# Two-layer trunk with attention, S5, LRU and pooling mixers

A Trainium2 kernel in Tile, and a series of changes to it. Each change is traced through the code, then its result is given.

The kernel keeps activations as feature-by-token tiles of 128 partitions and 1032 columns and runs two layers, `mixer0` and `mixer1`, each followed by `ffn`. Dense products go through `mm3`, which takes each operand as a high and a low float32r part and accumulates three matmuls per 128-deep block in PSUM, mostly in column chunks of 344. `mixer0` joins attention over the prompt and over cached pages with an S5 recurrence done in four calls of `s5_batch`; `mixer1` joins four gated linear recurrences with four windowed poolings. Large tiles share the slots of tag "X" (nine) and tag "S" (20 in `mixer0`, 22 in `mixer1`), weights pass through two-slot pools, and PSUM tiles of tag "ps" through four. All ordering between engines comes from tracked dependencies on the tiles, and a tile waits for a slot until an earlier tile of its tag has been accessed for the last time.

## The inputs

The reference program's inputs, by name, type and shape:

~~~text
x_prompt: float32 [1, 1024, 1024]
x_sample: float32 [8, 1, 1024]
cache_k: float32 [1, 160, 128, 8, 64]
cache_v: float32 [1, 160, 128, 4, 128]
page_table: int32 [8, 16]
state_s5_re: float32 [1, 8, 32, 64]
state_s5_im: float32 [1, 8, 32, 64]
state_conv: float32 [1, 8, 3, 512]
state_lru: float32 [1, 8, 512]
state_pool: float32 [1, 8, 15, 512]
norm_mix: float32 [2, 1024]
norm_ffn: float32 [2, 1024]
norm_final: float32 [1024]
w_in_ab: float32 [1, 1024, 2048]
w_out_ab: float32 [1, 1024, 1024]
s5_a_re: float32 [1, 32, 64]
s5_a_im: float32 [1, 32, 64]
s5_log_dt: float32 [1, 32]
s5_b_re: float32 [1, 32, 64, 16]
s5_b_im: float32 [1, 32, 64, 16]
s5_c_re: float32 [1, 32, 16, 64]
s5_c_im: float32 [1, 32, 16, 64]
s5_d: float32 [1, 512]
s5_w_glu: float32 [1, 512, 512]
s5_b_glu: float32 [1, 512]
diff_lq1: float32 [1, 64]
diff_lk1: float32 [1, 64]
diff_lq2: float32 [1, 64]
diff_lk2: float32 [1, 64]
diff_subln: float32 [1, 128]
w_in_cd: float32 [1, 1024, 1536]
w_out_cd: float32 [1, 1024, 1024]
conv_w: float32 [1, 4, 512]
conv_b: float32 [1, 512]
lru_wa: float32 [1, 8, 64, 64]
lru_ba: float32 [1, 512]
lru_wx: float32 [1, 8, 64, 64]
lru_bx: float32 [1, 512]
lru_lambda: float32 [1, 512]
pool_w: float32 [1, 4, 128, 128]
pool_scale: float32 [1, 512]
ffn_w_gate: float32 [2, 1024, 2816]
ffn_w_up: float32 [2, 1024, 2816]
ffn_w_down: float32 [2, 2816, 1024]
~~~

## The kernel

This version passes the check below. Parts that the changes do not touch are left out, as marked.

~~~python
import math
from contextlib import ExitStack
import numpy as np
import concourse.bass as bass
from concourse import mybir
F32 = mybir.dt.float32
F32R = mybir.dt.float32r
BF16 = mybir.dt.bfloat16
I32 = mybir.dt.int32
AF = mybir.ActivationFunctionType
ALU = mybir.AluOpType
AX = mybir.AxisListType
PSUM = bass.MemoryType.PSUM
DRAM = bass.MemoryType.DRAM
SEQ = 1024
NS = 8
NT = SEQ + NS
C3 = [(0, 344), (344, 344), (688, 344)]
NPAGE = 16
NPOOL = 160
PAST = 2048
JC = 128
PI = math.pi
FFN_CHUNKS = [[0, 1, 2, 3], [4, 5, 6, 7], [8, 9, 10, 11], [12, 13, 14, 15], [16, 17, 18], [19, 20, 21]]
WINDOWS = (2, 4, 8, 16)
def wtile(w):
    k, m = w.shape
    return np.ascontiguousarray(
        w.reshape(k // 128, 128, m // 128, 128).transpose(2, 1, 0, 3).reshape(m // 128, 128, k)
    )
def pair(a):
    g = a.shape[0]
    return np.ascontiguousarray(a.reshape(g // 2, 128, -1).transpose(1, 0, 2).reshape(128, -1))
def prep(x_prompt, x_sample, cache_k, cache_v, page_table, state_s5_re, state_s5_im, state_conv,
# ... lines 35 to 39 left out
    A = {}
# ... lines 41 to 94 left out
    A["rope"] = np.ascontiguousarray(np.stack([np.concatenate([c, c, c, c]), np.concatenate([-s, s, -s, s])], 1)
                                     .reshape(128, 2 * NT))
    A["ident"] = np.eye(128, dtype=f)
    qi = np.arange(128)
    A["mask"] = np.where(qi[None, :] > qi[:, None], f(-1e30), f(0)).astype(f)
    r32 = np.arange(128) % 32
    A["rowc"] = np.ascontiguousarray(np.stack([((r32 < 8) & (r32 % 2 == 0)), ((r32 < 8) & (r32 % 2 == 1))], 1)
                                     .astype(f))
    sel = (np.arange(128)[:, None, None] // 32 + 4 * np.arange(2)[None, :, None]) == np.arange(NS)[None, None]
    A["selb"] = np.ascontiguousarray(sel.reshape(128, 16).astype(f))
    A["jrow"] = np.arange(JC, dtype=f).reshape(1, JC)
    cnt = np.stack([1.0 / np.minimum(np.arange(16) + 1, w) for w in WINDOWS], 0).astype(f)
    A["icnt"] = np.ascontiguousarray(np.broadcast_to(cnt[None], (128, 4, 16)).reshape(128, 64))
    return A
OUTS = {
    "y": (1024, NT),
# ... lines 111 to 139 left out
class Trunk:
    def __init__(self, tc, a):
        self.tc, self.nc, self.a = tc, tc.nc, a
    def run(self):
        with ExitStack() as es:
            def pool(name, bufs, **kw):
                return es.enter_context(self.tc.tile_pool(name=name, bufs=bufs, **kw))
            self.const = pool("const", 1)
            self.wst = pool("wst", 2)
            self.whl = pool("whl", 2)
            self.sm = pool("sm", 2)
            self.dram = pool("dram", 1, space=DRAM)
            self.X = pool("X", 9)
            self.ps = pool("ps", 4, space=PSUM)
            self.constants()
            for l in range(2):
                (self.mixer0 if l == 0 else self.mixer1)()
                self.ffn(l)
            self.final()
    def ctile(self, name, shape, dt=F32):
        return self.const.tile(shape, dt, tag=name, name=name)
    def cload(self, name, shape, src):
        t = self.ctile(name, shape)
        self.nc.sync.dma_start(t, src)
        return t
    def constants(self):
        nc, a = self.nc, self.a
        self.gains = self.cload("gains", [128, 40], a["gains"])
        self.ones = self.ctile("ones", [128, 128])
        nc.vector.memset(self.ones, 1.0)
        self.ident = self.cload("ident", [128, 128], a["ident"])
        self.cols = self.cload("cols", [128, 40], a["cols"])
        self.R = self.ctile("R", [128, NT])
    def split(self, src, H, L):
        nc = self.nc
        nc.scalar.copy(H, src)
        nc.vector.tensor_tensor(L, src, H.bitcast(F32), ALU.subtract)
    def loadw(self, ap, n=1024):
        nc = self.nc
        st = self.wst.tile([128, 1024], F32, tag="wst", name="wst")
        nc.sync.dma_start(st[:, :n], ap)
        H = self.whl.tile([128, 8, 128], F32R, tag="wh", name="wh")
        L = self.whl.tile([128, 8, 128], F32R, tag="wl", name="wl")
        sv = st.rearrange("p (k m) -> p k m", m=128)[:, : n // 128]
        self.split(sv, H[:, : n // 128], L[:, : n // 128])
        return H, L
    def mm3(self, p, WH, WL, XH, XL, first, last):
        mm = self.nc.tensor.matmul
        mm(p, WH, XH, start=first, stop=False)
        mm(p, WH, XL, start=False, stop=False)
        mm(p, WL, XH, start=False, stop=last)
    def pst(self, name="ps"):
        return self.ps.tile([128, 512], F32, tag="ps", name=name)
    def dense(self, WH, WL, ks, X, sl, n):
        p = self.pst("pd")
        for i, k in enumerate(ks):
            H, L = X[i]
            self.mm3(p[:, :n], WH[:, k], WL[:, k], H[:, sl], L[:, sl], i == 0, i == len(ks) - 1)
        return p[:, :n]
    def rstd(self, R, v, n):
        nc = self.nc
        s = self.sm.tile([128, 512], F32, tag="t1", name="nsq")
        q = self.sm.tile([128, 512], F32, tag="t2", name="nq")
        s, q = s[:, :n], q[:, :n]
        nc.scalar.activation(s, v, AF.Sqrt)
        nc.vector.reciprocal(R, s)
        nc.vector.tensor_tensor(q, R, R, ALU.mult)
        nc.vector.tensor_tensor(q, q, v, ALU.mult)
        nc.vector.tensor_scalar(q, q, -0.5, 1.5, ALU.mult, ALU.add)
        nc.vector.tensor_tensor(R, R, q, ALU.mult)
    def norm(self, xs, which, pool, tag, split=True):
        nc = self.nc
        out = []
        acc = pool.tile([128, NT], F32, tag=tag, name="acc")
        for m in range(8):
            g = self.gains[:, which * 8 + m: which * 8 + m + 1]
            if split:
                H = pool.tile([128, NT], F32R, tag=tag, name=f"xh{m}")
                L = pool.tile([128, NT], F32R, tag=tag, name=f"xl{m}")
                nc.scalar.activation(H, xs[m], AF.Copy, scale=g)
                nc.vector.scalar_tensor_tensor(L, xs[m], g, H.bitcast(F32), ALU.mult, ALU.subtract)
                out.append((H, L))
            if m == 0:
                nc.scalar.activation(acc, xs[m], AF.Square)
            else:
                sq = pool.tile([128, NT], F32, tag=tag, name="sq")
                nc.scalar.activation(sq, xs[m], AF.Square)
                nc.vector.tensor_tensor(acc, acc, sq, ALU.add)
        for o, n in C3:
            p = self.pst("pn")
            nc.tensor.matmul(p[:, :n], self.ones, acc[:, o:o + n], start=True, stop=True)
            v = self.sm.tile([128, 512], F32, tag="t3", name="nv")
            nc.vector.tensor_scalar(v[:, :n], p[:, :n], 1.0 / 1024, 1e-6, ALU.mult, ALU.add)
            self.rstd(self.R[:, o:o + n], v[:, :n], n)
        return out, acc
    def ffn(self, l):
        nc, a = self.nc, self.a
        with self.tc.tile_pool(name=f"F{l}", bufs=29) as S:
            X, _ = self.norm(self.xs, 2 * l + 1, S, "S")
            hid = {}
            def gate_up(j):
                GH, GL = self.loadw(a[f"w_g{l}"][j])
                UH, UL = self.loadw(a[f"w_up{l}"][j])
                H = S.tile([128, NT], F32R, tag="S", name="hh")
                L = S.tile([128, NT], F32R, tag="S", name="hl")
                hid[j] = (H, L)
                for o, n in C3:
# ... lines 247 to 249 left out
                    t1 = self.sm.tile([128, 512], F32, tag="t1", name="t1")[:, :n]
                    t2 = self.sm.tile([128, 512], F32, tag="t2", name="t2")[:, :n]
# ... lines 252 to 256 left out
            def down(ci):
# ... lines 258 to 261 left out
                for mp in range(4):
                    o0 = base + mp * 2 * nk * 128
                    WH, WL = self.loadw(a[f"w_d{l}"][:, o0:o0 + 2 * nk * 128], 2 * nk * 128)
# ... lines 265 to 278 left out
    def out_proj(self, ws, mix):
        nc = self.nc
        for m in range(8):
            WH, WL = self.loadw(ws[m])
            for o, n in C3:
                sl = slice(o, o + n)
                p = self.dense(WH, WL, range(8), mix, sl, n)
                x = self.xs[m]
                nc.vector.tensor_tensor(x[:, sl], p, x[:, sl], ALU.add)
    def final(self):
        nc, a = self.nc, self.a
        with self.tc.tile_pool(name="E", bufs=4) as S:
            self.norm(self.xs, 4, S, "S", split=False)
            for m in range(8):
                y = S.tile([128, NT], F32, tag="S", name="y")
                nc.vector.scalar_tensor_tensor(y, self.xs[m], self.gains[:, 32 + m:33 + m], self.R, ALU.mult, ALU.mult)
                nc.sync.dma_start(a["y"][m * 128:(m + 1) * 128, :], y)
    def spill_x(self):
        self.xd = self.dram.tile([1024, NT], F32, tag="xd", name="xd")
        for m in range(8):
            self.nc.sync.dma_start(self.xd[m * 128:(m + 1) * 128, :], self.xs[m])
    def load_x(self, src):
        self.xs = []
        for m in range(8):
            t = self.X.tile([128, NT], F32, tag="X", name=f"x{m}")
            self.nc.sync.dma_start(t, src[m * 128:(m + 1) * 128, :])
            self.xs.append(t)
    def mixer0(self):
        tc, nc, a = self.tc, self.nc, self.a
        with ExitStack() as es:
            def pool(name, bufs, **kw):
                return es.enter_context(tc.tile_pool(name=name, bufs=bufs, **kw))
            self.S = pool("S0", 20)
            self.kv = pool("kv", 8)
            self.c0 = pool("c0", 1)
            self.sc = pool("sc", 2, space=PSUM)
            self.page_dmas = []
            self.load_x(a["x"])
            X, acc = self.norm(self.xs, 0, self.S, "S")
            self.token_rstd(acc)
            self.attn_consts()
            self.s5_consts()
            self.proj_u(X)
            self.proj_qk(X)
            self.proj_v(X)
            for i in range(4):
                self.s5_batch(i)
            steps = self.sample_steps()
            self.attn_out = [self.X.tile([128, NT], F32, tag="X", name=f"at{h}") for h in range(4)]
            for h in range(4):
                for G in range(2):
                    for s in steps[(2 * h + G) * 5:(2 * h + G) * 5 + 5]:
                        s()
                    self.attn(h, G)
            s5o = self.glu()
            mix = list(s5o)
            for h in range(4):
                H = self.S.tile([128, NT], F32R, tag="S", name="mh")
                L = self.S.tile([128, NT], F32R, tag="S", name="ml")
                self.split(self.attn_out[h], H, L)
                mix.append((H, L))
            self.load_x(a["x"])
            self.out_proj(a["w_o0"], mix)
    def c0tile(self, name, shape, dt=F32):
        return self.c0.tile(shape, dt, tag=name, name=name)
    def token_rstd(self, acc):
        nc = self.nc
        p = self.pst("ptr")
        for t in range(9):
            n = 128 if t < 8 else NS
            nc.tensor.matmul(p[:n, t:t + 1], acc[:, t * 128:t * 128 + n], self.ones[:, 0:1], start=True, stop=True)
        v = self.c0tile("rtv", [128, 9])
        nc.vector.memset(v[:, 8:9], 1.0)
        self.rtok = self.c0tile("rtok", [128, 9])
        nc.vector.tensor_scalar(v[:, 0:8], p[:, 0:8], 1.0 / 1024, 1e-6, ALU.mult, ALU.add)
        nc.vector.tensor_scalar(v[:NS, 8:9], p[:NS, 8:9], 1.0 / 1024, 1e-6, ALU.mult, ALU.add)
        self.rstd(self.rtok, v, 9)
    def attn_consts(self):
        nc, a = self.nc, self.a
        rope = [self.X.tile([128, NT], F32, tag="X", name=f"rope{i}") for i in range(2)]
        for i in range(2):
            nc.sync.dma_start(rope[i], a["rope"][:, i * NT:(i + 1) * NT])
            nc.vector.tensor_tensor(rope[i], rope[i], self.R, ALU.mult)
        self.rope = rope
        l4 = self.c0tile("l4", [128, 256])
        nc.sync.dma_start(l4, a["lam4"].broadcast_to([128, 256]))
        pr = self.c0tile("lpr", [128, 2, 64])
        nc.vector.tensor_tensor(pr, l4[:, 0:128].rearrange("p (a b) -> p a b", a=2),
                                l4[:, 128:256].rearrange("p (a b) -> p a b", a=2), ALU.mult)
        sm = self.c0tile("lsm", [128, 2])
        nc.vector.tensor_reduce(sm, pr, AX.X, ALU.add)
        e = self.exp_small(sm, "le", [128, 2])
        lam = self.c0tile("lam", [128, 1])
        nc.vector.tensor_tensor(lam, e[:, 0:1], e[:, 1:2], ALU.subtract)
        nc.vector.tensor_scalar(lam, lam, 0.8 - 0.6 * math.exp(0.0), None, ALU.add)
        self.nlam = self.c0tile("nlam", [128, 1])
        nc.vector.tensor_scalar(self.nlam, lam, -1.0, None, ALU.mult)
        rc = self.c0tile("rowc", [128, 2])
        nc.sync.dma_start(rc, a["rowc"])
        self.rowc = self.c0tile("rowcoef", [128, 1])
        nc.vector.scalar_tensor_tensor(self.rowc, rc[:, 1:2], self.nlam, rc[:, 0:1], ALU.mult, ALU.add)
        self.subg = self.c0tile("subg", [128, 1])
        nc.sync.dma_start(self.subg, a["subln"])
        nc.vector.tensor_scalar(self.subg, self.subg, 1.0 - (0.8 - 0.6 * math.exp(0.0)), None, ALU.mult)
        mf = self.c0tile("maskf", [128, 128])
        nc.sync.dma_start(mf, a["mask"])
        self.maskb = self.c0tile("maskb", [128, 128], BF16)
        nc.vector.tensor_copy(self.maskb, mf)
        self.identb = self.c0tile("identb", [128, 128], BF16)
        nc.vector.tensor_copy(self.identb, self.ident)
        self.selb = self.c0tile("selb", [128, 2, NS])
        nc.sync.dma_start(self.selb, a["selb"].rearrange("p (g b) -> p g b", g=2))
        self.pt = self.c0tile("pt", [1, 128], I32)
        nc.sync.dma_start(self.pt, a["pt"])
    def exp_small(self, x, name, shape, pool=None):
        V = self.nc.vector
        tile = lambda n, dt=F32: (pool or self.c0).tile(shape, dt, tag=name + n, name=name + n)
        k, r, e, i = tile("k"), tile("r"), tile("e"), tile("i", I32)
        V.tensor_scalar(k, x, 1.0 / math.log(2.0), 12582912.0, ALU.mult, ALU.add)
        V.tensor_scalar(k, k, 12582912.0, None, ALU.subtract)
        V.tensor_scalar(k, k, -126.0, 127.0, ALU.max, ALU.min)
        hi = 0.693359375
        V.scalar_tensor_tensor(r, k, -hi, x, ALU.mult, ALU.add)
        V.scalar_tensor_tensor(r, k, hi - math.log(2.0), r, ALU.mult, ALU.add)
        V.tensor_scalar(e, r, 1.0 / 5040, 1.0 / 720, ALU.mult, ALU.add)
        for d in (120, 24, 6, 2, 1, 1):
            V.tensor_tensor(e, e, r, ALU.mult)
            V.tensor_scalar(e, e, 1.0 / d, None, ALU.add)
        V.tensor_scalar(k, k, 127.0, None, ALU.add)
        V.tensor_copy(i, k)
        V.tensor_scalar(i, i, 23, None, ALU.logical_shift_left)
        V.tensor_tensor(e, e, i.bitcast(F32), ALU.mult)
        return e
    def proj_u(self, X):
        nc, a = self.nc, self.a
        self.us = [self.dram.tile([128, NT], F32, tag=f"us{i}", name=f"us{i}") for i in range(4)]
        for i in range(4):
            WH, WL = self.loadw(a["w_u"][i])
            u = self.X.tile([128, NT], F32, tag="X", name="u")
            uv = u[:, 0:SEQ].rearrange("p (s j) -> p j s", j=JC)
            for o, n in C3:
                p = self.dense(WH, WL, range(8), X, slice(o, o + n), n)
                m = min(o + n, SEQ) - o
                nc.vector.tensor_tensor(uv[:, o // 8:(o + m) // 8, :], p[:, 0:m].rearrange("p (j s) -> p j s", s=8),
                                        self.R[:, o:o + m].rearrange("p (j s) -> p j s", s=8), ALU.mult)
                if m < n:
                    nc.vector.tensor_tensor(u[:, SEQ:NT], p[:, m:n], self.R[:, SEQ:NT], ALU.mult)
            nc.sync.dma_start(self.us[i], u)
    def proj_qk(self, X):
        nc, a = self.nc, self.a
        self.qd = [self.dram.tile([128, SEQ], F32, tag=f"qd{h}", name=f"qd{h}") for h in range(4)]
        self.kd = [self.dram.tile([128, SEQ], F32, tag=f"kd{h}", name=f"kd{h}") for h in range(4)]
# ... lines 431 to 433 left out
        for isk in range(2):
            for h in range(4):
                WH, WL = self.loadw(a["w_k" if isk else "w_q"][h])
                e = self.X.tile([128, NT], F32, tag="X", name="qe")
                es = self.X.tile([128, NT], F32, tag="X", name="qs")
# ... lines 439 to 456 left out
    def proj_v(self, X):
        nc, a = self.nc, self.a
        self.V = [self.S.tile([128, 2, 512], F32, tag="S", name=f"v{i}") for i in range(4)]
        self.vsam = self.c0tile("vsam", [NS, 512])
        for hf in range(2):
            W = [self.loadw(a["w_v"][2 * hf + i]) for i in range(2)]
            cs = slice(hf * 256, hf * 256 + 256)
            for t in range(9):
# ... lines 465 to 467 left out
                for k in range(8):
                    H, L = [w[:, 2 * (k % 4):2 * (k % 4) + 2].rearrange("p a b -> p (a b)") for w in W[k // 4]]
                    XH, XL = X[k]
# ... lines 471 to 479 left out
    def attn(self, h, G):
        nc = self.nc
        S = self.S
        if G == 0:
            self.qk = []
            for c in range(2):
                r = slice(c * 64, c * 64 + 64)
                kk = S.tile([128, SEQ], F32, tag="S", name="kk")
                qq = S.tile([128, SEQ], F32, tag="S", name="qq")
# ... lines 489 to 492 left out
                KH = S.tile([128, SEQ], F32R, tag="S", name="KH")
                KL = S.tile([128, SEQ], F32R, tag="S", name="KL")
                Q = S.tile([128, SEQ], F32R, tag="S", name="Q")
# ... lines 496 to 499 left out
        wT = [S.tile([128, 2, 512], F32, tag="S", name=f"wT{i}") for i in range(2 * G + 2)]
        for qi in range(4):
# ... lines 502 to 504 left out
            for c in range(2):
                Q, KH, KL = self.qk[c]
                ps = self.sc.tile([128, 1024], F32, tag="sc", name="sc")
# ... lines 508 to 515 left out
                mx = self.sm.tile([128, 1], F32, tag=f"mx{c}", name="mx")
                nc.vector.tensor_reduce(mx, ps[:, :nk], AX.X, ALU.max)
                nc.vector.tensor_scalar(mx, mx, -0.125, None, ALU.mult)
                p = S.tile([128, SEQ], F32, tag="S", name=f"P{c}")
                sm = self.sm.tile([128, 1], F32, tag=f"sm{c}", name="sm")
# ... lines 521 to 542 left out
    def subln(self, o, n, dst):
        nc = self.nc
        sq = self.sm.tile([128, 512], F32, tag="t1", name="osq")
        nc.scalar.activation(sq[:, :n], o[:, :n], AF.Square)
        p = self.pst("psn")
        nc.tensor.matmul(p[:, :n], self.ones, sq[:, :n], start=True, stop=True)
        v = self.sm.tile([128, 512], F32, tag="t3", name="ov")
        nc.vector.tensor_scalar(v[:, :n], p[:, :n], 1.0 / 128, 1e-5, ALU.mult, ALU.add)
        r = self.sm.tile([128, 512], F32, tag="t4", name="orr")
        self.rstd(r[:, :n], v[:, :n], n)
        nc.vector.scalar_tensor_tensor(dst, o[:, :n], self.subg, r[:, :n], ALU.mult, ALU.mult)
    def load_page(self, dst, src, i):
        nc = self.nc
        with ExitStack() as es:
            if len(self.page_dmas) >= 8:
                es.enter_context(self.tc.issue_after(self.page_dmas[-8].ins))
            r = nc.sync.value_load(self.pt[0:1, i:i + 1], min_val=0, max_val=NPOOL - 1)
        d = nc.sync.dma_start(dst, src[bass.ds(r, 1)].rearrange("o p n -> (o p) n"))
        self.page_dmas.append(d)
    def sample_steps(self):
# ... lines 563 to 565 left out
        def scores(g, ch):
            def f():
                if ch == 0:
                    st[g] = [self.S.tile([128, 1024], F32, tag="S", name=f"ss{g}") for _ in range(2)]
                    st[g, "n"] = self.c0tile(f"ssn{g}", [128, 1])
                p = self.pst("pss")
                kt = []
                for j in range(4):
                    t = self.kv.tile([128, 512], F32, tag="kv", name="kt")
# ... lines 575 to 591 left out
        def soft(g):
            def f():
# ... lines 594 to 610 left out
                wt = [self.S.tile([128, 8, 128], F32, tag="S", name="swT") for _ in range(2)]
# ... lines 612 to 624 left out
                st[g, "o"] = self.sc.tile([128, 1024], F32, tag="sc", name="so")
            return f
        def pv(g, c):
            def f():
# ... lines 629 to 631 left out
                for j in range(4):
                    t = self.kv.tile([128, 512], F32, tag="kv", name="vt")
# ... lines 634 to 643 left out
                o = self.sm.tile([128, 512], F32, tag="t1", name="so")
# ... lines 645 to 650 left out
                oT = self.sm.tile([128, 512], F32, tag="t2", name="oT")
# ... lines 652 to 656 left out
                if g == 1:
                    dst = self.sm.tile([128, 512], F32, tag="t4", name="sd")[:, 0:32]
# ... lines 659 to 677 left out
    def s5_consts(self):
        nc, a = self.nc, self.a
        T = self.c0tile
        V = nc.vector
# ... lines 682 to 684 left out
        bcs = self.X.tile([128, NT], F32, tag="X", name="s5bc")
# ... lines 686 to 690 left out
        nc.sync.dma_start(self.dsk, a["s5d"])
        step = self.exp_small(ldt, "stp", [128, 16])
        xr, xi = T("s5xr", [128, 16]), T("s5xi", [128, 16])
        V.tensor_tensor(xr, are, step, ALU.mult)
        V.tensor_tensor(xi, aim, step, ALU.mult)
        mag = self.exp_small(xr, "mag", [128, 16])
        k = T("s5k", [128, 16])
        V.tensor_scalar(k, xi, 1.0 / (2 * PI), 12582912.0, ALU.mult, ALU.add)
        V.tensor_scalar(k, k, 12582912.0, None, ALU.subtract)
        c1 = float(np.float32(6.28125))
        c2 = float(np.float32(2 * PI - 6.28125))
        c3 = float(np.float32(2 * PI - 6.28125 - float(np.float32(2 * PI - 6.28125))))
        for cc in (c1, c2, c3):
            V.scalar_tensor_tensor(xi, k, -cc, xi, ALU.mult, ALU.add)
# ... lines 705 to 710 left out
        t1, t2 = T("s5t1", [128, 16]), T("s5t2", [128, 16])
        def cmul(orr, oi, ar, ai, br, bi):
            V.tensor_tensor(t1, ar, br, ALU.mult)
            V.tensor_tensor(t2, ai, bi, ALU.mult)
            V.tensor_tensor(t1, t1, t2, ALU.subtract)
            V.tensor_tensor(t2, ar, bi, ALU.mult)
            V.tensor_tensor(oi, ai, br, ALU.mult)
            V.tensor_tensor(oi, oi, t2, ALU.add)
            V.tensor_copy(orr, t1)
# ... lines 720 to 722 left out
        V.memset(lp[:, 1, 0], 0.0)
        V.tensor_tensor(lp[:, 0, 1], mag, cs, ALU.mult)
        V.tensor_tensor(lp[:, 1, 1], mag, sn, ALU.mult)
        for n in range(2, 9):
            b, c = n // 2, n - n // 2
            cmul(lp[:, 0, n], lp[:, 1, n], lp[:, 0, b], lp[:, 1, b], lp[:, 0, c], lp[:, 1, c])
        x8 = T("s5x8", [128, 16])
        V.tensor_scalar(x8, xr, 8.0, None, ALU.mult)
        self.rho = self.exp_small(x8, "rho", [128, 16])
        tu, self.thi, self.tlo = T("s5tu", [128, 16]), T("s5thi", [128, 16]), T("s5tlo", [128, 16])
        V.tensor_scalar(tu, xi, 8 / (2 * PI), None, ALU.mult)
        V.tensor_scalar(k, tu, 12582912.0, 12582912.0, ALU.add, ALU.subtract)
        V.tensor_tensor(tu, tu, k, ALU.subtract)
        V.tensor_scalar(self.thi, tu, 3072.0, 3072.0, ALU.add, ALU.subtract)
        V.tensor_tensor(self.tlo, tu, self.thi, ALU.subtract)
        self.jrow = T("s5j", [128, JC])
        nc.sync.dma_start(self.jrow, a["jrow"].broadcast_to([128, JC]))
        fr, fi, den = T("s5fr", [128, 16]), T("s5fi", [128, 16]), T("s5den", [128, 16])
        nr = T("s5nr", [128, 16])
        V.tensor_scalar(nr, lp[:, 0, 1], 1.0, None, ALU.subtract)
        ni = lp[:, 1, 1]
        V.tensor_tensor(den, are, are, ALU.mult)
        V.tensor_tensor(t1, aim, aim, ALU.mult)
        V.tensor_tensor(den, den, t1, ALU.add)
        V.reciprocal(den, den)
        V.tensor_tensor(fr, nr, are, ALU.mult)
        V.tensor_tensor(t1, ni, aim, ALU.mult)
# ... lines 750 to 759 left out
        V.tensor_tensor(tb, bim, bc(fi), ALU.mult)
        V.tensor_tensor(self.bb[:, 0], self.bb[:, 0], tb, ALU.subtract)
        V.tensor_tensor(self.bb[:, 1], bre, bc(fi), ALU.mult)
        V.tensor_tensor(tb, bim, bc(fr), ALU.mult)
# ... lines 764 to 767 left out
        self.spo = T("s5spo", [128, 2, 16])
        self.sso = T("s5sso", [128, 2, 16, NS])
    def s5_batch(self, i):
        nc, a = self.nc, self.a
        V, G = nc.vector, nc.gpsimd
        i0 = 4 * i
        S = lambda shape, name, dt=F32: self.X.tile(shape, dt, tag="X", name=name)
        with self.tc.tile_pool(name=f"s5b{i}", bufs=1) as B:
            E = S([128, 2, 4, JC], "E")
            Er, Ei = E[:, 0], E[:, 1]
            tt = S([128, 4, 144], "tt")
            t = tt[:, :, 0:JC]
            sh = [128, 4, JC]
            jr = self.jrow.unsqueeze(1).broadcast_to(sh)
            V.tensor_tensor(Ei, self.thi[:, i0:i0 + 4].unsqueeze(2).broadcast_to(sh), jr, ALU.mult)
            V.tensor_scalar(t, Ei, 12582912.0, 12582912.0, ALU.add, ALU.subtract)
            V.tensor_tensor(Ei, Ei, t, ALU.subtract)
            V.tensor_tensor(t, self.tlo[:, i0:i0 + 4].unsqueeze(2).broadcast_to(sh), jr, ALU.mult)
            V.tensor_tensor(Ei, Ei, t, ALU.add)
            V.tensor_scalar(t, Ei, 12582912.0, 12582912.0, ALU.add, ALU.subtract)
            V.tensor_tensor(Ei, Ei, t, ALU.subtract)
            nc.scalar.activation(Er, Ei, AF.Sin, scale=PI)
            nc.scalar.activation(Ei, Ei, AF.Sin, scale=float(np.nextafter(np.float32(2 * PI), np.float32(0))))
            V.tensor_tensor(Er, Er, Er, ALU.mult)
            V.tensor_scalar(Er, Er, -2.0, 1.0, ALU.mult, ALU.add)
            lpr = self.lp[:, 0, :, i0:i0 + 4]
            lpi = self.lp[:, 1, :, i0:i0 + 4]
            CLr = S([128, 4, 9, 16], "CLr")
            CLi = S([128, 4, 9, 16], "CLi")
            tc_ = S([128, 4, 9, 16], "tc")
            sh = [128, 4, 9, 16]
            lr = lpr.rearrange("p n i -> p i n").unsqueeze(3).broadcast_to(sh)
            li = lpi.rearrange("p n i -> p i n").unsqueeze(3).broadcast_to(sh)
            cr = self.cc[:, 0, i0:i0 + 4].unsqueeze(2).broadcast_to(sh)
            ci = self.cc[:, 1, i0:i0 + 4].unsqueeze(2).broadcast_to(sh)
            TT = lambda o, x, y, op: V.tensor_tensor(o, x, y, op)
# ... lines 804 to 811 left out
            BL = S([128, 2, 4, 8, 16], "BL")
# ... lines 813 to 826 left out
            SU = S([128, 2, 4, 128], "SU")
            SU = [SU[:, r] for r in range(2)]
# ... lines 829 to 845 left out
            dd = B.tile([16, 8, 16], F32, name="dd")
# ... lines 847 to 849 left out
            TG = S([128, 8, 128], "TG")
# ... lines 851 to 853 left out
            U = S([128, 8, 144], "U")
# ... lines 855 to 877 left out
            ts_ = B.tile([128, 4, NS], F32, name="ts_")
            TT(so_r, lr1, hr, ALU.mult)
            TT(ts_, li1, hi, ALU.mult)
            TT(so_r, so_r, ts_, ALU.subtract)
            TT(so_r, so_r, Vb[0][:, :, 128:136], ALU.add)
            TT(so_i, lr1, hi, ALU.mult)
            TT(ts_, li1, hr, ALU.mult)
            TT(so_i, so_i, ts_, ALU.add)
            TT(so_i, so_i, Vb[1][:, :, 128:136], ALU.add)
            W = S([128, 2, 4, JC], "W")
            Wr, Wi = W[:, 0], W[:, 1]
            t = S([128, 4, 144], "tt")[:, :, 0:JC]
            vr, vi = Vb[0][:, :, 0:JC], Vb[1][:, :, 0:JC]
            TT(Wr, vr, Er, ALU.mult)
            TT(t, vi, Ei, ALU.mult)
            TT(Wr, Wr, t, ALU.add)
            TT(Wi, vi, Er, ALU.mult)
            TT(t, vr, Ei, ALU.mult)
            TT(Wi, Wi, t, ALU.subtract)
            rho = B.tile([128, 4, JC], F32, name="rho")
            V.tensor_copy(rho, self.rho[:, i0:i0 + 4].unsqueeze(2).broadcast_to([128, 4, JC]))
            V.memset(rho[:, :, 0:1], 0.0)
            Gt = S([128, 2, 4, JC], "Gt")
# ... lines 901 to 904 left out
            H = S([128, 2, 4, 137], "H")
            H = [H[:, r] for r in range(2)]
# ... lines 907 to 909 left out
            Hr, Hi = H[0][:, :, 9:137], H[1][:, :, 9:137]
            TT(Hr, Gr, Er, ALU.mult)
            TT(t, Gi, Ei, ALU.mult)
            TT(Hr, Hr, t, ALU.subtract)
            TT(Hi, Gi, Er, ALU.mult)
            TT(t, Gr, Ei, ALU.mult)
            TT(Hi, Hi, t, ALU.add)
            for r in range(2):
                V.tensor_copy(self.spo[:, r, i0:i0 + 4], H[r][:, :, 136])
            z = S([128, 8, 136], "z")
            zv = z.rearrange("p (q l) j -> p l q j", l=2)
            for gl in range(2):
                pr = slice(gl * 64, gl * 64 + 64)
                for q0 in (0, 2):
                    p = self.pst("py")
                    for x in range(2):
                        q = q0 + x
                        o = p[:, x * 136:x * 136 + 136]
                        nc.tensor.matmul(o, TG[:, 2 * q + gl], U[:, 2 * q + gl, 0:136], start=True, stop=False)
                        nc.tensor.matmul(o, CLr[pr, q, 1:9].rearrange("p n c -> p (n c)"), H[0][pr, q, 0:136],
                                         start=False, stop=False)
                        nc.tensor.matmul(o, CLi[pr, q, 1:9].rearrange("p n c -> p (n c)"), H[1][pr, q, 0:136],
                                         start=False, stop=True)
                    nc.scalar.activation(zv[:, gl, q0:q0 + 2], p[:, :272].rearrange("p (q j) -> p q j", j=136),
                                         AF.Gelu_apprx_tanh)
            if i == 0:
                self.zs = []
            zd = self.dram.tile([128, NT], F32, tag=f"zd{i}", name=f"zd{i}")
            self.zs.append(zd)
            for t_ in range(8):
                nc.sync.dma_start(zd[:, t_ * JC:(t_ + 1) * JC].rearrange("(g c) j -> c g j", c=16),
                                  z[16 * t_:16 * t_ + 16, :, 8:136])
            nc.sync.dma_start(zd[:, SEQ:NT].rearrange("(g c) j -> c g j", c=16), z[0:16, :, 0:8])
# ... lines 943 to 945 left out
    def glu(self):
        nc, a = self.nc, self.a
        zf, Z = [], []
        for i in range(4):
            z = self.X.tile([128, NT], F32, tag="X", name=f"z{i}")
            nc.sync.dma_start(z, self.zs[i])
            H = self.S.tile([128, NT], F32R, tag="S", name="zh")
            L = self.S.tile([128, NT], F32R, tag="S", name="zl")
# ... lines 954 to 957 left out
        for mp in range(2):
            WH, WL = self.loadw(a["w_glu"][mp])
            for mi in range(2):
                m = mp * 2 + mi
                g = self.S.tile([128, NT], F32, tag="S", name="gt")
# ... lines 963 to 965 left out
                f = self.S.tile([128, NT], F32, tag="S", name="gf")
# ... lines 967 to 970 left out
                H = self.S.tile([128, NT], F32R, tag="S", name="mh")
                L = self.S.tile([128, NT], F32R, tag="S", name="ml")
# ... lines 973 to 975 left out
    def mixer1(self):
        nc, a = self.nc, self.a
        V = nc.vector
        with ExitStack() as es:
            def pool(name, bufs, **kw):
                return es.enter_context(self.tc.tile_pool(name=name, bufs=bufs, **kw))
            self.S = S = pool("S1", 22)
            c1 = pool("c1", 1)
            M = pool("M1", 1)
            self.c0 = c1
            X, _ = self.norm(self.xs, 2, S, "S")
            self.spill_x()
            bd = c1.tile([128, 12, 128], F32, name="bd")
            nc.sync.dma_start(bd, a["w_bd"].rearrange("p (n m) -> p n m", m=128))
            icnt = c1.tile([128, 4, 16], F32, name="icnt")
            nc.sync.dma_start(icnt, a["icnt"].rearrange("p (g n) -> p g n", g=4))
            col = lambda n, m: self.cols[:, 4 * n + m:4 * n + m + 1]
            lam = self.cols[:, 16:20]
            ab, z, z2, acc = [c1.tile([128, 4], F32, name=f"sp{n}") for n in range(4)]
            V.tensor_scalar(ab, lam, -1.0, None, ALU.mult)
            V.tensor_tensor(ab, ab, lam, ALU.max)
            V.tensor_scalar(ab, ab, -1.0, None, ALU.mult)
            ex = self.exp_small(ab, "spe", [128, 4], c1)
            V.tensor_scalar(z, ex, 2.0, None, ALU.add)
            V.reciprocal(z, z)
            V.tensor_tensor(z, z, ex, ALU.mult)
            V.tensor_tensor(z2, z, z, ALU.mult)
            V.memset(acc, 1.0 / 17)
            for d in (15, 13, 11, 9, 7, 5, 3, 1):
                V.tensor_tensor(acc, acc, z2, ALU.mult)
                V.tensor_scalar(acc, acc, 1.0 / d, None, ALU.add)
            V.tensor_tensor(acc, acc, z, ALU.mult)
            V.tensor_scalar(ab, lam, -1.0, 0.0, ALU.mult, ALU.max)
            V.scalar_tensor_tensor(acc, acc, 2.0, ab, ALU.mult, ALU.add)
            half = c1.tile([128, 4], F32, name="sphalf")
            V.tensor_scalar(half, acc, 4.0, None, ALU.mult)
            mix = []
            def proj(m, dst, o0):
                WH, WL = self.loadw(a["w_i1"][m])
                for o, n in C3:
                    p = self.dense(WH, WL, range(8), X, slice(o, o + n), n)
                    q = min(o + n, SEQ) - o
                    V.tensor_tensor(dst[:, o0 + o:o0 + o + q], p[:, :q], self.R[:, o:o + q], ALU.mult)
                    if q < n:
                        yield p[:, q:n]
            def gates(xc, idx, bias):
                g = S.tile([128, NT], F32, tag="S", name="g")
                for o, n in C3:
                    p = self.pst("pg")
                    nc.tensor.matmul(p[:, :n], bd[:, idx], xc[:, o:o + n], start=True, stop=True)
                    nc.scalar.activation(g[:, o:o + n], p[:, :n], AF.Sigmoid, bias=bias)
                return g
            def lru(i):
                xl = M.tile([128, 3 + SEQ], F32, tag="xl", bufs=2, name="xl")
                V.memset(xl[:, 0:3], 0.0)
                es_ = M.tile([128, NS, 4], F32, tag="es", bufs=2, name="es")
# ... lines 1032 to 1034 left out
                co = M.tile([128, 9, 3], F32, tag="co", bufs=2, name="co")
# ... lines 1036 to 1038 left out
                xc = S.tile([128, NT], F32, tag="S", name="xc")
# ... lines 1040 to 1047 left out
                d = S.tile([128, NT], F32, tag="S", name="d")
# ... lines 1049 to 1055 left out
                hs = S.tile([128, NT], F32, tag="S", name="hs")
                V.tensor_tensor_scan(hs[:, 0:SEQ], d[:, 0:SEQ], gi[:, 0:SEQ], 0.0, ALU.mult, ALU.add)
                h0 = M.tile([128, NS], F32, tag="h0", bufs=2, name="h0")
# ... lines 1059 to 1062 left out
                gt = self.X.tile([128, NT], F32, tag="X", name="gt")
                for ps in proj(i, gt, 0):
                    V.tensor_tensor(gt[:, SEQ:NT], ps, self.R[:, SEQ:NT], ALU.mult)
                nc.scalar.activation(gt, gt, AF.Gelu_apprx_tanh)
                V.tensor_tensor(gt, gt, hs, ALU.mult)
                return gt
            def pooling(g):
                w = WINDOWS[g]
                xp = M.tile([128, 15 + SEQ], F32, tag="xp", bufs=2, name="xp")
                V.memset(xp[:, 0:15], 0.0)
                ep = M.tile([128, NS, 16], F32, tag="ep", bufs=2, name="ep")
# ... lines 1074 to 1081 left out
                bufs = [M.tile([128, 15 + SEQ], F32, tag=f"pb{q}", bufs=1, name=f"pb{q}") for q in range(2)]
                cur = xp
                b = 0
                while n < w:
                    lo = 15 - (w - 2 * n)
                    dst = bufs[b]
                    V.tensor_tensor(dst[:, lo:15 + SEQ], cur[:, lo:15 + SEQ], cur[:, lo - n:15 + SEQ - n], ALU.add)
                    cur, b, n = dst, b ^ 1, 2 * n
                po = S.tile([128, NT], F32, tag="S", name="po")
                V.scalar_tensor_tensor(po[:, 0:SEQ], cur[:, 15:15 + SEQ], 1.0 / w, xp[:, 15:15 + SEQ], ALU.mult, ALU.subtract)
                V.tensor_tensor(po[:, 0:w], cur[:, 15:15 + w], icnt[:, g, 0:w], ALU.mult)
                V.tensor_tensor(po[:, 0:w], po[:, 0:w], xp[:, 15:15 + w], ALU.subtract)
                ws = M.tile([128, NS], F32, tag="ws", bufs=2, name="ws")
                V.tensor_reduce(ws, ep[:, :, 16 - w:16], AX.X, ALU.add)
                V.scalar_tensor_tensor(po[:, SEQ:NT], ws, 1.0 / w, ep[:, :, 15], ALU.mult, ALU.subtract)
                y = self.X.tile([128, NT], F32, tag="X", name="py")
                for o, n in C3:
                    p = self.pst("pp")
                    nc.tensor.matmul(p[:, :n], bd[:, 8 + g], po[:, o:o + n], start=True, stop=True)
                    nc.scalar.activation(y[:, o:o + n], p[:, :n], AF.Copy, scale=col(5, g))
                return y
            outs = [None] * 8
            for i in range(4):
                outs[i] = lru(i)
                outs[4 + i] = pooling(i)
            for y in outs:
                H = S.tile([128, NT], F32R, tag="S", name="mh")
                L = S.tile([128, NT], F32R, tag="S", name="ml")
                self.split(y, H, L)
                mix.append((H, L))
            self.load_x(self.xd)
            self.out_proj(a["w_o1"], mix)
def body(tc, a):
    Trunk(tc, a).run()
def kernel(**inputs):
    import concourse.bacc as bacc
    import concourse.tile as tile
    from concourse.bass_utils import run_bass_kernel_spmd
    arrays = prep(**{k: np.asarray(v) for k, v in inputs.items()})
    nc = bacc.Bacc("TRN2", target_bir_lowering=False, num_devices=1)
    a = {}
    for name, v in arrays.items():
        a[name] = nc.dram_tensor(f"in_{name}", v.shape, mybir.dt.from_np(v.dtype), kind="ExternalInput").ap()
    for name, shape in OUTS.items():
        a[name] = nc.dram_tensor(f"out_{name}", shape, F32, kind="ExternalOutput").ap()
# ... lines 1127 to 1131 left out
~~~

## The check

Each version is built for the chip and then run in the instruction-level simulator with its race detector on. The run must end, and the outputs must be finite and agree with the reference within bounds. A version can fail by a data race (a PSUM bank conflict among them), a semaphore race, a deadlock, NaN or inf, wrong values, a read of memory that it has not written, or a refusal by the build. The simulator fills memory that was never written with NaN and refuses most reads of bytes that still belong to an earlier tile. Tile gives a tile its slot at its first write; tiles of one tag take their slots in the order in which the code first writes them, while other ready work may be reordered; a deadlock over slots is found when the kernel is built.

## Change 1, to the kernel above

~~~diff
--- before.py
+++ after.py
@@ -102,7 +102,6 @@
                                      .astype(f))
     sel = (np.arange(128)[:, None, None] // 32 + 4 * np.arange(2)[None, :, None]) == np.arange(NS)[None, None]
     A["selb"] = np.ascontiguousarray(sel.reshape(128, 16).astype(f))
-    A["jrow"] = np.arange(JC, dtype=f).reshape(1, JC)
     cnt = np.stack([1.0 / np.minimum(np.arange(16) + 1, w) for w in WINDOWS], 0).astype(f)
     A["icnt"] = np.ascontiguousarray(np.broadcast_to(cnt[None], (128, 4, 16)).reshape(128, 64))
     return A
@@ -726,17 +725,14 @@
         for n in range(2, 9):
             b, c = n // 2, n - n // 2
             cmul(lp[:, 0, n], lp[:, 1, n], lp[:, 0, b], lp[:, 1, b], lp[:, 0, c], lp[:, 1, c])
-        x8 = T("s5x8", [128, 16])
-        V.tensor_scalar(x8, xr, 8.0, None, ALU.mult)
-        self.rho = self.exp_small(x8, "rho", [128, 16])
-        tu, self.thi, self.tlo = T("s5tu", [128, 16]), T("s5thi", [128, 16]), T("s5tlo", [128, 16])
-        V.tensor_scalar(tu, xi, 8 / (2 * PI), None, ALU.mult)
-        V.tensor_scalar(k, tu, 12582912.0, 12582912.0, ALU.add, ALU.subtract)
-        V.tensor_tensor(tu, tu, k, ALU.subtract)
-        V.tensor_scalar(self.thi, tu, 3072.0, 3072.0, ALU.add, ALU.subtract)
-        V.tensor_tensor(self.tlo, tu, self.thi, ALU.subtract)
-        self.jrow = T("s5j", [128, JC])
-        nc.sync.dma_start(self.jrow, a["jrow"].broadcast_to([128, JC]))
+        rc, ri = T("s5rc", [128, 16]), T("s5ri", [128, 16])
+        V.tensor_copy(rc, cs)
+        V.tensor_copy(ri, sn)
+        self.rho = T("s5rho", [128, 16])
+        V.tensor_copy(self.rho, mag)
+        for _ in range(3):
+            cmul(rc, ri, rc, ri, rc, ri)
+            V.tensor_tensor(self.rho, self.rho, self.rho, ALU.mult)
         fr, fi, den = T("s5fr", [128, 16]), T("s5fi", [128, 16]), T("s5den", [128, 16])
         nr = T("s5nr", [128, 16])
         V.tensor_scalar(nr, lp[:, 0, 1], 1.0, None, ALU.subtract)
@@ -765,6 +761,7 @@
         self.cc = T("s5cc", [128, 2, 16, 16])
         V.tensor_copy(self.cc[:, 0], cre)
         V.tensor_copy(self.cc[:, 1], cim)
+        self.rot1 = (rc, ri)
         self.spo = T("s5spo", [128, 2, 16])
         self.sso = T("s5sso", [128, 2, 16, NS])
     def s5_batch(self, i):
@@ -774,22 +771,30 @@
         S = lambda shape, name, dt=F32: self.X.tile(shape, dt, tag="X", name=name)
         with self.tc.tile_pool(name=f"s5b{i}", bufs=1) as B:
             E = S([128, 2, 4, JC], "E")
-            Er, Ei = E[:, 0], E[:, 1]
+            V.tensor_copy(E[:, 0, :, 1], self.rot1[0][:, i0:i0 + 4])
+            V.tensor_copy(E[:, 1, :, 1], self.rot1[1][:, i0:i0 + 4])
+            V.memset(E[:, 0, :, 0:1], 1.0)
+            V.memset(E[:, 1, :, 0:1], 0.0)
             tt = S([128, 4, 144], "tt")
-            t = tt[:, :, 0:JC]
-            sh = [128, 4, JC]
-            jr = self.jrow.unsqueeze(1).broadcast_to(sh)
-            V.tensor_tensor(Ei, self.thi[:, i0:i0 + 4].unsqueeze(2).broadcast_to(sh), jr, ALU.mult)
-            V.tensor_scalar(t, Ei, 12582912.0, 12582912.0, ALU.add, ALU.subtract)
-            V.tensor_tensor(Ei, Ei, t, ALU.subtract)
-            V.tensor_tensor(t, self.tlo[:, i0:i0 + 4].unsqueeze(2).broadcast_to(sh), jr, ALU.mult)
-            V.tensor_tensor(Ei, Ei, t, ALU.add)
-            V.tensor_scalar(t, Ei, 12582912.0, 12582912.0, ALU.add, ALU.subtract)
-            V.tensor_tensor(Ei, Ei, t, ALU.subtract)
-            nc.scalar.activation(Er, Ei, AF.Sin, scale=PI)
-            nc.scalar.activation(Ei, Ei, AF.Sin, scale=float(np.nextafter(np.float32(2 * PI), np.float32(0))))
-            V.tensor_tensor(Er, Er, Er, ALU.mult)
-            V.tensor_scalar(Er, Er, -2.0, 1.0, ALU.mult, ALU.add)
+            mr = B.tile([128, 2, 4], F32, name="mr")
+            V.tensor_copy(mr[:, 0], self.rot1[0][:, i0:i0 + 4])
+            V.tensor_copy(mr[:, 1], self.rot1[1][:, i0:i0 + 4])
+            mt = B.tile([128, 2, 4], F32, name="mt")
+            w = 2
+            while w < JC:
+                V.tensor_tensor(mt[:, 0], mr[:, 0], mr[:, 0], ALU.mult)
+                V.tensor_tensor(mt[:, 1], mr[:, 1], mr[:, 1], ALU.mult)
+                V.scalar_tensor_tensor(mr[:, 1], mr[:, 0], 2.0, mr[:, 1], ALU.mult, ALU.mult)
+                V.tensor_tensor(mr[:, 0], mt[:, 0], mt[:, 1], ALU.subtract)
+                br = mr[:, 0].unsqueeze(2).broadcast_to([128, 4, w])
+                bi = mr[:, 1].unsqueeze(2).broadcast_to([128, 4, w])
+                V.tensor_tensor(E[:, 0, :, w:2 * w], E[:, 0, :, 0:w], br, ALU.mult)
+                V.tensor_tensor(tt[:, :, 0:w], E[:, 1, :, 0:w], bi, ALU.mult)
+                V.tensor_tensor(E[:, 0, :, w:2 * w], E[:, 0, :, w:2 * w], tt[:, :, 0:w], ALU.subtract)
+                V.tensor_tensor(E[:, 1, :, w:2 * w], E[:, 0, :, 0:w], bi, ALU.mult)
+                V.tensor_tensor(tt[:, :, 0:w], E[:, 1, :, 0:w], br, ALU.mult)
+                V.tensor_tensor(E[:, 1, :, w:2 * w], E[:, 1, :, w:2 * w], tt[:, :, 0:w], ALU.add)
+                w *= 2
             lpr = self.lp[:, 0, :, i0:i0 + 4]
             lpi = self.lp[:, 1, :, i0:i0 + 4]
             CLr = S([128, 4, 9, 16], "CLr")
@@ -884,9 +889,10 @@
             TT(ts_, li1, hr, ALU.mult)
             TT(so_i, so_i, ts_, ALU.add)
             TT(so_i, so_i, Vb[1][:, :, 128:136], ALU.add)
+            Er, Ei = E[:, 0], E[:, 1]
             W = S([128, 2, 4, JC], "W")
             Wr, Wi = W[:, 0], W[:, 1]
-            t = S([128, 4, 144], "tt")[:, :, 0:JC]
+            t = tt[:, :, 0:JC]
             vr, vi = Vb[0][:, :, 0:JC], Vb[1][:, :, 0:JC]
             TT(Wr, vr, Er, ALU.mult)
             TT(t, vi, Ei, ALU.mult)
~~~

The change builds the rotation table `E` in `s5_batch` by repeated doubling from `rot1`, gets `rho` by squaring `mag` three times, and keeps one `tt` tile for the whole batch. Two things are to be checked: whether `cmul(rc, ri, rc, ri, rc, ri)` and the `w` loop put the right power in every column of `E`, and whether the nine `X` slots suffice with `tt` held until its last use.

`cmul` forms `t1` as `ar*br - ai*bi` and `t2` as `ar*bi` before it writes `oi`, and it writes `orr` last. With `rc` and `ri` in every role one call squares the rotation, so three calls give power 8, and three squarings take `mag` to power 8 as well. In the loop `mr` is squared first, so at `w` = 2, 4, 8, 16, 32, 64 it holds power `w`, and columns 0 to `w` - 1 times it fill the next `w` columns. All 128 columns get their own power. An fp32 error near 1e-7 grows with the power, 1016 at most, to about 1e-4.

Up to `U` the printed `X` requests are `E`, `tt`, `CLr`, `CLi`, `tc_`, `BL`, `SU`, `TG` and `U`: nine, for nine slots. `W` then takes a slot that an earlier tile has given up; in the version it starts from, the second `tt`, requested right after `W`, took such a slot too. From there both hold the same tiles. `z` is written only after `H` is complete, when `E` and `tt` have had their last reads.

Verdict: it passes the check.

Result: the version passed the check.

## Change 2, on top of change 1

~~~diff
--- before.py
+++ after.py
@@ -389,25 +389,16 @@
         nc.sync.dma_start(self.selb, a["selb"].rearrange("p (g b) -> p g b", g=2))
         self.pt = self.c0tile("pt", [1, 128], I32)
         nc.sync.dma_start(self.pt, a["pt"])
-    def exp_small(self, x, name, shape, pool=None):
-        V = self.nc.vector
-        tile = lambda n, dt=F32: (pool or self.c0).tile(shape, dt, tag=name + n, name=name + n)
-        k, r, e, i = tile("k"), tile("r"), tile("e"), tile("i", I32)
-        V.tensor_scalar(k, x, 1.0 / math.log(2.0), 12582912.0, ALU.mult, ALU.add)
-        V.tensor_scalar(k, k, 12582912.0, None, ALU.subtract)
-        V.tensor_scalar(k, k, -126.0, 127.0, ALU.max, ALU.min)
-        hi = 0.693359375
-        V.scalar_tensor_tensor(r, k, -hi, x, ALU.mult, ALU.add)
-        V.scalar_tensor_tensor(r, k, hi - math.log(2.0), r, ALU.mult, ALU.add)
-        V.tensor_scalar(e, r, 1.0 / 5040, 1.0 / 720, ALU.mult, ALU.add)
-        for d in (120, 24, 6, 2, 1, 1):
-            V.tensor_tensor(e, e, r, ALU.mult)
-            V.tensor_scalar(e, e, 1.0 / d, None, ALU.add)
-        V.tensor_scalar(k, k, 127.0, None, ALU.add)
-        V.tensor_copy(i, k)
-        V.tensor_scalar(i, i, 23, None, ALU.logical_shift_left)
-        V.tensor_tensor(e, e, i.bitcast(F32), ALU.mult)
-        return e
+    def exp_small(self, x, name, shape):
+        nc = self.nc
+        t = self.c0tile(name + "t", shape)
+        d = self.c0tile(name + "d", shape)
+        nc.scalar.activation(t, x, AF.Tanh, scale=0.25)
+        nc.vector.tensor_scalar(d, t, -1.0, 1.0, ALU.mult, ALU.add)
+        nc.vector.reciprocal(d, d)
+        nc.vector.scalar_tensor_tensor(d, t, 1.0, d, ALU.add, ALU.mult)
+        nc.vector.tensor_tensor(d, d, d, ALU.mult)
+        return d
     def proj_u(self, X):
         nc, a = self.nc, self.a
         self.us = [self.dram.tile([128, NT], F32, tag=f"us{i}", name=f"us{i}") for i in range(4)]
@@ -689,6 +680,7 @@
         self.dsk = T("s5dsk", [16, 32])
         nc.sync.dma_start(self.dsk, a["s5d"])
         step = self.exp_small(ldt, "stp", [128, 16])
+        V.tensor_tensor(step, step, step, ALU.mult)
         xr, xi = T("s5xr", [128, 16]), T("s5xi", [128, 16])
         V.tensor_tensor(xr, are, step, ALU.mult)
         V.tensor_tensor(xi, aim, step, ALU.mult)
@@ -997,11 +989,10 @@
             nc.sync.dma_start(icnt, a["icnt"].rearrange("p (g n) -> p g n", g=4))
             col = lambda n, m: self.cols[:, 4 * n + m:4 * n + m + 1]
             lam = self.cols[:, 16:20]
-            ab, z, z2, acc = [c1.tile([128, 4], F32, name=f"sp{n}") for n in range(4)]
+            ab, ex, z, z2, acc = [c1.tile([128, 4], F32, name=f"sp{n}") for n in range(5)]
             V.tensor_scalar(ab, lam, -1.0, None, ALU.mult)
             V.tensor_tensor(ab, ab, lam, ALU.max)
-            V.tensor_scalar(ab, ab, -1.0, None, ALU.mult)
-            ex = self.exp_small(ab, "spe", [128, 4], c1)
+            nc.scalar.activation(ex, ab, AF.Exp, scale=-1.0)
             V.tensor_scalar(z, ex, 2.0, None, ALU.add)
             V.reciprocal(z, z)
             V.tensor_tensor(z, z, ex, ALU.mult)
~~~

The change rewrites `exp_small` with `AF.Tanh`, a reciprocal and a square, squares `step` after its call in `s5_consts`, and computes `ex` in `mixer1` with `AF.Exp`. Two things are to be checked: whether `exp_small` returns the exponential accurately over the ranges of `sm`, `ldt` and `xr`, and whether `step` equals the reference's time step when `xr` and `xi` read it.

With `t` the hyperbolic tangent of `x / 4`, the new lines form `1 - t`, invert it, multiply by `1 + t` and square. The quotient `(1 + t) / (1 - t)` is the exponential of `x / 2`, so the returned `d` is the exponential of `x` itself. A table error of 4 ULP in `t`, about 2.4e-7, grows through the cancellation in `1 - t` or `1 + t` to 2.4e-7 times the exponential of `|x| / 2`: 4e-5 at `|x|` = 10. The rewrite is an accurate exponential.

For `step` the call therefore returns the exponential of `ldt`, with the needed square already done by `nc.vector.tensor_tensor(d, d, d, ALU.mult)`. The added `V.tensor_tensor(step, step, step, ALU.mult)` squares once more, on the same tile and ahead of both readers, and leaves the exponential of `2 * ldt`. The diff does not change what reaches `ldt`, so a time step of 0.01 is read as 0.0001.

`xr` and `xi` scale `are` and `aim` by that value. `mag`, `lp`, `rho` and the rotation follow it, and the S5 states in `self.spo` and `self.sso` are wrong.

Verdict: it gives wrong values.

Result: the version gave wrong values.

~~~text
output 0 (1, 1024, 1024): relative error 3.840e-03 (under 2e-2 is asked for); farthest at (0, 53, 557): -1.9991378784179688 for -1.827539324760437
output 1 (8, 1, 1024): relative error 6.366e-02 (under 2e-2 is asked for); farthest at (3, 0, 823): 6.435152053833008 for 8.546765327453613
output 2 (1, 1, 1024, 8, 64): relative error 5.973e-07 (under 2e-2 is asked for); farthest at (0, 0, 625, 2, 24): -3.51231050491333 for -3.5123040676116943
output 3 (1, 1, 1024, 4, 128): relative error 5.940e-07 (under 2e-2 is asked for); farthest at (0, 0, 464, 0, 69): -2.238558769226074 for -2.238553047180176
output 4 (1, 8, 1, 8, 64): relative error 4.400e-07 (under 2e-2 is asked for); farthest at (0, 3, 0, 4, 22): 1.5491430759429932 for 1.549144983291626
[cut]
~~~

## Change 3, on top of change 1

~~~diff
--- before.py
+++ after.py
@@ -389,25 +389,16 @@
         nc.sync.dma_start(self.selb, a["selb"].rearrange("p (g b) -> p g b", g=2))
         self.pt = self.c0tile("pt", [1, 128], I32)
         nc.sync.dma_start(self.pt, a["pt"])
-    def exp_small(self, x, name, shape, pool=None):
-        V = self.nc.vector
-        tile = lambda n, dt=F32: (pool or self.c0).tile(shape, dt, tag=name + n, name=name + n)
-        k, r, e, i = tile("k"), tile("r"), tile("e"), tile("i", I32)
-        V.tensor_scalar(k, x, 1.0 / math.log(2.0), 12582912.0, ALU.mult, ALU.add)
-        V.tensor_scalar(k, k, 12582912.0, None, ALU.subtract)
-        V.tensor_scalar(k, k, -126.0, 127.0, ALU.max, ALU.min)
-        hi = 0.693359375
-        V.scalar_tensor_tensor(r, k, -hi, x, ALU.mult, ALU.add)
-        V.scalar_tensor_tensor(r, k, hi - math.log(2.0), r, ALU.mult, ALU.add)
-        V.tensor_scalar(e, r, 1.0 / 5040, 1.0 / 720, ALU.mult, ALU.add)
-        for d in (120, 24, 6, 2, 1, 1):
-            V.tensor_tensor(e, e, r, ALU.mult)
-            V.tensor_scalar(e, e, 1.0 / d, None, ALU.add)
-        V.tensor_scalar(k, k, 127.0, None, ALU.add)
-        V.tensor_copy(i, k)
-        V.tensor_scalar(i, i, 23, None, ALU.logical_shift_left)
-        V.tensor_tensor(e, e, i.bitcast(F32), ALU.mult)
-        return e
+    def exp_small(self, x, name, shape):
+        nc = self.nc
+        t = self.c0tile(name + "t", shape)
+        d = self.c0tile(name + "d", shape)
+        nc.scalar.activation(t, x, AF.Tanh, scale=0.25)
+        nc.vector.tensor_scalar(d, t, -1.0, 1.0, ALU.mult, ALU.add)
+        nc.vector.reciprocal(d, d)
+        nc.vector.scalar_tensor_tensor(d, t, 1.0, d, ALU.add, ALU.mult)
+        nc.vector.tensor_tensor(d, d, d, ALU.mult)
+        return d
     def proj_u(self, X):
         nc, a = self.nc, self.a
         self.us = [self.dram.tile([128, NT], F32, tag=f"us{i}", name=f"us{i}") for i in range(4)]
@@ -997,11 +988,10 @@
             nc.sync.dma_start(icnt, a["icnt"].rearrange("p (g n) -> p g n", g=4))
             col = lambda n, m: self.cols[:, 4 * n + m:4 * n + m + 1]
             lam = self.cols[:, 16:20]
-            ab, z, z2, acc = [c1.tile([128, 4], F32, name=f"sp{n}") for n in range(4)]
+            ab, ex, z, z2, acc = [c1.tile([128, 4], F32, name=f"sp{n}") for n in range(5)]
             V.tensor_scalar(ab, lam, -1.0, None, ALU.mult)
             V.tensor_tensor(ab, ab, lam, ALU.max)
-            V.tensor_scalar(ab, ab, -1.0, None, ALU.mult)
-            ex = self.exp_small(ab, "spe", [128, 4], c1)
+            nc.scalar.activation(ex, ab, AF.Exp, scale=-1.0)
             V.tensor_scalar(z, ex, 2.0, None, ALU.add)
             V.reciprocal(z, z)
             V.tensor_tensor(z, z, ex, ALU.mult)
~~~

The change rewrites `exp_small` with `AF.Tanh`, a reciprocal and a square, drops its `pool` argument, and computes `ex` in `mixer1` with `AF.Exp`. Two things are to be checked: whether the returned `d` equals the exponential of `x` accurately enough for `sm`, `ldt` and `xr`, and whether `ex` is the exponential of minus the absolute value of `lam` before `ab` is rewritten.

`t` is the hyperbolic tangent of `x / 4`; `d` becomes `1 - t`, its reciprocal, that times `1 + t`, and the square. Since `(1 + t) / (1 - t)` is the exponential of `x / 2`, `d` is the exponential of `x`. The Trainium skill, page "ScalarE: Activation LUTs", budgets tanh at 4 ULP, about 2.4e-7 below 1, which the cancellation raises to 2.4e-7 times the exponential of `|x| / 2`. An error of 2e-2 takes `|x|` above 22, a time step under 3e-10. Near zero it stays about 2.4e-7, and even `mag` at power 1024 is off by a few 1e-4. The printed calls for `sm`, `ldt` and `xr` pass three arguments, and `c0tile` gives each name its own slot.

In `mixer1` the `ALU.max` of `-lam` and `lam` puts the absolute value in `ab`, and scale -1.0 negates it inside the activation. `V.tensor_scalar(z, ex, 2.0, None, ALU.add)` reads `ex` and waits for it. The rewrite of `ab` after the series has a tracked dependency on the activation's read. `ex` is the exponential wanted.

Verdict: it passes the check.

Result: the version passed the check.

## Change 4, on top of change 3

~~~diff
--- before.py
+++ after.py
@@ -292,15 +292,11 @@
                 y = S.tile([128, NT], F32, tag="S", name="y")
                 nc.vector.scalar_tensor_tensor(y, self.xs[m], self.gains[:, 32 + m:33 + m], self.R, ALU.mult, ALU.mult)
                 nc.sync.dma_start(a["y"][m * 128:(m + 1) * 128, :], y)
-    def spill_x(self):
-        self.xd = self.dram.tile([1024, NT], F32, tag="xd", name="xd")
-        for m in range(8):
-            self.nc.sync.dma_start(self.xd[m * 128:(m + 1) * 128, :], self.xs[m])
-    def load_x(self, src):
+    def load_x(self):
         self.xs = []
         for m in range(8):
             t = self.X.tile([128, NT], F32, tag="X", name=f"x{m}")
-            self.nc.sync.dma_start(t, src[m * 128:(m + 1) * 128, :])
+            self.nc.sync.dma_start(t, self.a["x"][m * 128:(m + 1) * 128, :])
             self.xs.append(t)
     def mixer0(self):
         tc, nc, a = self.tc, self.nc, self.a
@@ -311,8 +307,7 @@
             self.kv = pool("kv", 8)
             self.c0 = pool("c0", 1)
             self.sc = pool("sc", 2, space=PSUM)
-            self.page_dmas = []
-            self.load_x(a["x"])
+            self.load_x()
             X, acc = self.norm(self.xs, 0, self.S, "S")
             self.token_rstd(acc)
             self.attn_consts()
@@ -336,7 +331,7 @@
                 L = self.S.tile([128, NT], F32R, tag="S", name="ml")
                 self.split(self.attn_out[h], H, L)
                 mix.append((H, L))
-            self.load_x(a["x"])
+            self.load_x()
             self.out_proj(a["w_o0"], mix)
     def c0tile(self, name, shape, dt=F32):
         return self.c0.tile(shape, dt, tag=name, name=name)
@@ -543,12 +538,8 @@
         nc.vector.scalar_tensor_tensor(dst, o[:, :n], self.subg, r[:, :n], ALU.mult, ALU.mult)
     def load_page(self, dst, src, i):
         nc = self.nc
-        with ExitStack() as es:
-            if len(self.page_dmas) >= 8:
-                es.enter_context(self.tc.issue_after(self.page_dmas[-8].ins))
-            r = nc.sync.value_load(self.pt[0:1, i:i + 1], min_val=0, max_val=NPOOL - 1)
-        d = nc.sync.dma_start(dst, src[bass.ds(r, 1)].rearrange("o p n -> (o p) n"))
-        self.page_dmas.append(d)
+        r = nc.sync.value_load(self.pt[0:1, i:i + 1], min_val=0, max_val=NPOOL - 1)
+        nc.sync.dma_start(dst, src[bass.ds(r, 1)].rearrange("o p n -> (o p) n"))
     def sample_steps(self):
         nc, a = self.nc, self.a
         steps = []
@@ -680,6 +671,7 @@
         self.dsk = T("s5dsk", [16, 32])
         nc.sync.dma_start(self.dsk, a["s5d"])
         step = self.exp_small(ldt, "stp", [128, 16])
+        V.tensor_tensor(step, step, step, ALU.mult)
         xr, xi = T("s5xr", [128, 16]), T("s5xi", [128, 16])
         V.tensor_tensor(xr, are, step, ALU.mult)
         V.tensor_tensor(xi, aim, step, ALU.mult)
@@ -914,21 +906,20 @@
             for r in range(2):
                 V.tensor_copy(self.spo[:, r, i0:i0 + 4], H[r][:, :, 136])
             z = S([128, 8, 136], "z")
-            zv = z.rearrange("p (q l) j -> p l q j", l=2)
-            for gl in range(2):
-                pr = slice(gl * 64, gl * 64 + 64)
-                for q0 in (0, 2):
-                    p = self.pst("py")
-                    for x in range(2):
-                        q = q0 + x
-                        o = p[:, x * 136:x * 136 + 136]
-                        nc.tensor.matmul(o, TG[:, 2 * q + gl], U[:, 2 * q + gl, 0:136], start=True, stop=False)
-                        nc.tensor.matmul(o, CLr[pr, q, 1:9].rearrange("p n c -> p (n c)"), H[0][pr, q, 0:136],
-                                         start=False, stop=False)
-                        nc.tensor.matmul(o, CLi[pr, q, 1:9].rearrange("p n c -> p (n c)"), H[1][pr, q, 0:136],
-                                         start=False, stop=True)
-                    nc.scalar.activation(zv[:, gl, q0:q0 + 2], p[:, :272].rearrange("p (q j) -> p q j", j=136),
-                                         AF.Gelu_apprx_tanh)
+            for g0 in range(0, 8, 3):
+                gs = list(range(g0, min(8, g0 + 3)))
+                p = self.pst("py")
+                for x, g in enumerate(gs):
+                    q, gl = g // 2, g % 2
+                    pr = slice(gl * 64, gl * 64 + 64)
+                    o = p[:, x * 136:x * 136 + 136]
+                    nc.tensor.matmul(o, TG[:, g], U[:, g, 0:136], start=True, stop=False)
+                    nc.tensor.matmul(o, CLr[pr, q, 1:9].rearrange("p n c -> p (n c)"), H[0][pr, q, 0:136],
+                                     start=False, stop=False)
+                    nc.tensor.matmul(o, CLi[pr, q, 1:9].rearrange("p n c -> p (n c)"), H[1][pr, q, 0:136],
+                                     start=False, stop=True)
+                nc.scalar.activation(z[:, g0:g0 + len(gs)], p[:, :136 * len(gs)].rearrange("p (g j) -> p g j", j=136),
+                                     AF.Gelu_apprx_tanh)
             if i == 0:
                 self.zs = []
             zd = self.dram.tile([128, NT], F32, tag=f"zd{i}", name=f"zd{i}")
@@ -981,7 +972,6 @@
             M = pool("M1", 1)
             self.c0 = c1
             X, _ = self.norm(self.xs, 2, S, "S")
-            self.spill_x()
             bd = c1.tile([128, 12, 128], F32, name="bd")
             nc.sync.dma_start(bd, a["w_bd"].rearrange("p (n m) -> p n m", m=128))
             icnt = c1.tile([128, 4, 16], F32, name="icnt")
@@ -1056,7 +1046,7 @@
                 V.tensor_tensor(h0, h0, d[:, SEQ:NT], ALU.mult)
                 V.tensor_tensor(hs[:, SEQ:NT], h0, gi[:, SEQ:NT], ALU.add)
                 nc.sync.dma_start(a["lruo"][i * 128:(i + 1) * 128, :], hs[:, SEQ - 1:NT])
-                gt = self.X.tile([128, NT], F32, tag="X", name="gt")
+                gt = S.tile([128, NT], F32, tag="S", name="gt")
                 for ps in proj(i, gt, 0):
                     V.tensor_tensor(gt[:, SEQ:NT], ps, self.R[:, SEQ:NT], ALU.mult)
                 nc.scalar.activation(gt, gt, AF.Gelu_apprx_tanh)
@@ -1090,7 +1080,7 @@
                 ws = M.tile([128, NS], F32, tag="ws", bufs=2, name="ws")
                 V.tensor_reduce(ws, ep[:, :, 16 - w:16], AX.X, ALU.add)
                 V.scalar_tensor_tensor(po[:, SEQ:NT], ws, 1.0 / w, ep[:, :, 15], ALU.mult, ALU.subtract)
-                y = self.X.tile([128, NT], F32, tag="X", name="py")
+                y = S.tile([128, NT], F32, tag="S", name="py")
                 for o, n in C3:
                     p = self.pst("pp")
                     nc.tensor.matmul(p[:, :n], bd[:, 8 + g], po[:, o:o + n], start=True, stop=True)
@@ -1105,7 +1095,6 @@
                 L = S.tile([128, NT], F32R, tag="S", name="ml")
                 self.split(y, H, L)
                 mix.append((H, L))
-            self.load_x(self.xd)
             self.out_proj(a["w_o1"], mix)
 def body(tc, a):
     Trunk(tc, a).run()
~~~

The change keeps `xs` resident through `mixer1`, moves `gt` and `y` to pool `S`, drops `issue_after` from `load_page`, squares `step`, and groups the `py` matmuls by three. Two things are to be checked: whether `step` equals the reference's time step when `xr` and `xi` read it, and whether 22 `S` slots cover the tiles of `X`, `outs` and each `lru` and `pooling` call.

`exp_small` ends by squaring the exponential of `ldt / 2`; the added product makes `step` the exponential of `2 * ldt`, so `xr` and `xi` read a wrong time step. The grouped `py` matmuls are a further risk: `gl = g % 2` brings stationary operands from partitions 0 and 64 into one bank, where the Trainium skill's PSUM page leaves the ordering of row tiles to software. Either could show only when the kernel runs; slots are settled at the build.

`X` holds 16 `S` slots, since `proj(i, gt, 0)` reads it up to `i` = 3. `outs` is split after the loop, so two `gt` and two `y` hold four more by `lru(2)`: 20 of 22. `xc` takes the 21st. `bd` has 12 blocks, four for pooling, so each `lru` has two gates, and the first `g` takes the 22nd.

The second `g` needs a slot while `xc` is still to be multiplied by its result and the first gate's result is owed to the scan. The `gt` through which `X` drains and the `mh` tiles that drain `outs` come later in the tag's order. Nothing can be released: deadlock.

Verdict: it deadlocks.

Result: the version deadlocked.

~~~text
DeadlockException: Deadlock detected!
Tile wh_16750 (needed by I-16752, InstTensorCopy from kernel.py::174) is waiting for a slot of tag 'wh' (without tag= or offset=, a tile's tag is its name) of pool 'whl' (bufs=2); all of that tag's slots are held by wh_16546, wh_16637.
Tile wst_16974 (needed by I-16975, InstDMACopy from kernel.py::179) is waiting for a slot of tag 'wst' (without tag= or offset=, a tile's tag is its name) of pool 'wst' (bufs=2); all of that tag's slots are held by wst_16748, wst_16883.
[cut]
~~~
